# A change to a kernel

A Trainium2 kernel in Tile. Each change is traced through the code before it is run; then its result is given, and at the end why.

## The inputs

From the reference program:

~~~python
D_MODEL = 1024
BATCH = 1
SEQ = 512
DEPTH = 1
GRID_W = 64
CTX_LEN = 256
N_HEADS = 4
D_KEY = D_MODEL // 2
D_VAL = D_MODEL
HEAD_K = D_KEY // N_HEADS
HEAD_V = D_VAL // N_HEADS
DECAY_RANK = 16
DECAY_TAU = 16.0
CHUNK = 64
D_CONV = D_MODEL
CONV_W = 3
D_FF = ((-(-8 * D_MODEL // 3)) + 255) // 256 * 256
EPS = 1e-6
IN_SPLITS = (D_KEY, D_KEY, D_VAL, D_VAL, 2 * DECAY_RANK, D_CONV, D_CONV, D_CONV, D_MODEL, D_MODEL)
N_IN = sum(IN_SPLITS)
kernel_name = "hybrid_gla_shortconv_dit_block"
_drawn_inputs = setup_inputs
def setup_inputs(seed: int = 0) -> dict:
    key = jax.random.key(seed)
    ks = jax.random.split(key, 20)
    nrm = lambda k, shape, s: jax.random.normal(k, shape, jnp.float32) * s
    return {
        "x": nrm(ks[0], (BATCH, SEQ, D_MODEL), 1.0),
        "c": nrm(ks[1], (BATCH, D_MODEL), 1.0),
        "ctx": nrm(ks[2], (BATCH, CTX_LEN, D_MODEL), 1.0),
        "c_ctx": nrm(ks[3], (D_MODEL,), 1.0),
        "w_ada": nrm(ks[4], (DEPTH, D_MODEL, 6 * D_MODEL), 0.5 * D_MODEL ** -0.5),
        "b_ada": nrm(ks[5], (DEPTH, 6 * D_MODEL), 0.01),
        "g_mix": 1.0 + nrm(ks[6], (DEPTH, D_MODEL), 0.02),
        "w_in": nrm(ks[7], (DEPTH, D_MODEL, N_IN), D_MODEL ** -0.5),
        "w_dec_up": nrm(ks[8], (DEPTH, 2, DECAY_RANK, D_KEY), DECAY_RANK ** -0.5),
        "b_dec": nrm(ks[9], (DEPTH, 2, D_KEY), 0.1),
        "g_head": 1.0 + nrm(ks[10], (DEPTH, HEAD_V), 0.02),
        "w_gla_out": nrm(ks[11], (DEPTH, D_VAL, D_MODEL), D_VAL ** -0.5),
        "w_conv": nrm(ks[12], (DEPTH, CONV_W, D_CONV), CONV_W ** -0.5),
        "w_conv_out": nrm(ks[13], (DEPTH, D_CONV, D_MODEL), D_CONV ** -0.5),
        "w_mix_out": nrm(ks[14], (DEPTH, D_MODEL, D_MODEL), D_MODEL ** -0.5),
        "g_ffn": 1.0 + nrm(ks[15], (DEPTH, D_MODEL), 0.02),
        "w_ffn_in": nrm(ks[16], (DEPTH, D_MODEL, 2 * D_FF), D_MODEL ** -0.5),
        "w_ffn_out": nrm(ks[17], (DEPTH, D_FF, D_MODEL), D_FF ** -0.5),
        "g_final": 1.0 + nrm(ks[18], (D_MODEL,), 0.02),
    }
def setup_inputs(seed=0):
    import zlib
    import numpy as np
    out = dict(_drawn_inputs(seed))
    spreads = {}
    factors = {'ctx': 14.554,
     'c_ctx': 22.611,
     'b_ada': 4.45,
     'g_mix': 6.622,
     'w_dec_up': 3.214,
     'b_dec': 64.0,
     'g_head': 176.717,
     'g_ffn': 64.0,
     'g_final': 23.818}
    for name, (base, spread) in spreads.items():
        noise = np.random.default_rng([zlib.crc32(name.encode()), seed]).standard_normal(out[name].shape)
        drawn = base * np.exp(spread * noise) if base else spread * noise
        out[name] = __import__('jax').numpy.asarray(drawn.astype(out[name].dtype))
    for name, factor in factors.items():
        out[name] = (out[name] * factor).astype(out[name].dtype)
    return out
~~~

## The kernel

This version passes the check below. Parts that the changes do not touch are left out, as marked.

~~~python
from contextlib import ExitStack
import concourse.bass as bass
import concourse.tile as tile
from concourse import mybir
from concourse._compat import with_exitstack
from concourse.masks import make_identity
F32 = mybir.dt.float32
F32R = mybir.dt.float32r
BF16 = mybir.dt.bfloat16
U8 = mybir.dt.uint8
AF = mybir.ActivationFunctionType
ALU = mybir.AluOpType
PSUM = bass.MemoryType.PSUM
P = 128
D = 1024
KT = D // P
T = 512
TC = 256
NT = T // P
NC_ = TC // P
H = 4
HV = 256
CH = 64
DFF = 2816
FT = DFF // P
EPS = 1e-6
INV_TAU = 1.0 / 16.0
QSCALE = 128.0 ** -0.5
ORDER0 = "17 B 3 B 4 B 6 B 9 B 1 F0 5 B 1 kt0 1 A 4 F1 kv0 4 kt1 1 A 1 A 2 kv1 3 A 3 o 8 A 13 ot"
ORDER = "10 B 1 B 2 B 6 B 9 B 4 B F0 17 kt0 F1 A 2 kv0 2 kt1 11 kv1 A A 1 A A 2 o 33 ot"
ORDER3 = "3 B 4 B 3 B 12 B 4 B B 9 F1 F0 11 kt0 5 kv0 2 kt1 11 kv1 13 o 10 ot"
CQ, CK, CV, CG, CD = 0, 512, 1024, 2048, 3072
CCB, CCC, CCH, CGA, CGB = 3104, 4128, 5152, 6176, 7200
R_GM, R_GF, R_BA, R_GH, R_BD, R_WC, R_N = 0, 8, 16, 64, 66, 74, 98
@with_exitstack
def hybrid_block(ctx: ExitStack, tc: tile.TileContext, x, c, ctxt, c_ctx, w_ada, b_ada, g_mix, w_in,
                 w_dec_up, b_dec, g_head, w_gla_out, w_conv, w_conv_out, w_mix_out, g_ffn,
                 w_ffn_in, w_ffn_out, g_final, out):
    nc = tc.nc
    x, ctxt, out = x[0], ctxt[0], out[0]
    w_ada, w_in, w_gla_out, w_conv_out, w_mix_out = (w[0] for w in (w_ada, w_in, w_gla_out, w_conv_out, w_mix_out))
    w_ffn_in, w_ffn_out = w_ffn_in[0], w_ffn_out[0]
    cst = ctx.enter_context(tc.tile_pool(name="cst", bufs=1))
    wp = ctx.enter_context(tc.tile_pool(name="wp", bufs=3))
    up = ctx.enter_context(tc.tile_pool(name="up", bufs=1))
    sm = ctx.enter_context(tc.tile_pool(name="sm", bufs=4))
    ps = ctx.enter_context(tc.tile_pool(name="ps", bufs=8, space=PSUM))
    NU = 10
    NX = 29
    G3 = 4
    def u2(name, dt=F32, shape=(P, 512)):
        return up.tile(list(shape), dt, tag="u2", name=name, bufs=NU)
    def uv(name, dt=F32, shape=(P, 512)):
        return up.tile(list(shape), dt, tag="uv", name=name, bufs=6)
    def hbig(name):
        t = [up.tile([P, 4, T], F32R, tag="hb", name=f"{name}{i}", bufs=4) for i in range(4)]
        return t[:2], t[2:]
    def uh(name, dt=F32, shape=(P, 512)):
        return up.tile(list(shape), dt, tag="uh", name=name, bufs=8)
    def uo(name, dt=F32, shape=(P, 512)):
        return up.tile(list(shape), dt, tag="uo", name=name, bufs=8)
    def ux(name, dt=F32, shape=(P, 512)):
        return ep.tile(list(shape), dt, tag="ux", name=name, bufs=NX)
    def bank(name, shape=(P, 512)):
        return ps.tile(list(shape), F32, tag="ps", name=name, bufs=3)
    def gbank(name, shape=(P, 512)):
        return ps.tile(list(shape), F32, tag="pg", name=name, bufs=5)
    pinned = [False]
    def pin(ins):
        if pinned[0]:
            tc.keep_in_program_order(ins)
    class Pinned:
        def __init__(self, engine):
            self.engine = engine
        def __getattr__(self, op):
            return lambda *a, **k: pin(getattr(self.engine, op)(*a, **k))
    act_, dve = Pinned(nc.scalar), Pinned(nc.vector)
    def f32(ap):
        return ap.bitcast(F32)
    def split(src, hi, lo):
        act_.copy(hi, src)
        dve.tensor_sub(lo, src, f32(hi))
    def raw_unit(src, name):
        a, b = src.shape[0] // P, src.shape[1]
        r = wp.tile([P, a, b], F32, tag="raw", name=f"r_{name}", bufs=4)
        nc.sync.dma_start(r, src.rearrange("(a p) b -> p a b", p=P))
        return r
    def split_raw(r, name):
        shp = list(r.shape)
        hi = wp.tile(shp, F32R, tag="whi", name=f"h_{name}", bufs=4)
        lo = wp.tile(shp, F32R, tag="wlo", name=f"l_{name}", bufs=4)
        split(r, hi, lo)
        return hi, lo
    class Slab:
        def __init__(self, w, c0, n, name, k0=0, k1=KT):
            per = 1024 // n
            self.u = []
            for k in range(k0, k1, per):
                e = min(k + per, k1)
                hl = split_raw(raw_unit(w[k * P:e * P, c0:c0 + n], f"{name}_{k}"), f"{name}_{k}")
                self.u += [(hl, i) for i in range(e - k)]
            self.k0 = k0
        def at(self, k, cs):
            (hi, lo), i = self.u[k - self.k0]
            return hi[:, i, cs], lo[:, i, cs]
    def pe_pin(ins):
        if pinned[0]:
            tc.keep_in_program_order(ins)
    def mm(*a, **k):
        pe_pin(nc.tensor.matmul(*a, **k))
    def tr(*a):
        pe_pin(nc.tensor.transpose(*a))
    def mm3(o, a, b, start, stop):
        mm(o, a[0], b[0], start=start, stop=False)
        mm(o, a[0], b[1], start=False, stop=False)
        mm(o, a[1], b[0], start=False, stop=stop)
    def rstd_of(ss, n, width, name):
        r = sm.tile([P, n], F32, tag=f"rs{n}", name=f"rs_{name}")
        act_.activation(r, ss, AF.Sqrt, bias=eps, scale=1.0 / width)
        dve.reciprocal(r, r)
        return r
    hp = tc.alloc_tile_pool(name="hp", bufs=1)
    def token_load(i):
        if i < NT:
            xt = hp.tile([P, D], F32, tag="xt", name=f"xt{i}", bufs=4)
            nc.sync.dma_start(xt, x[i * P:(i + 1) * P, :])
        else:
            xt = wp.tile([P, D], F32, tag="raw", name=f"xt{i}", bufs=4)
            nc.sync.dma_start(xt, ctxt[(i - NT) * P:(i - NT + 1) * P, :])
        return xt
    c_rows = cst.tile([16, P], F32, name="c_rows")
    nc.sync.dma_start(c_rows[0:8, :], c.rearrange("o (r f) -> (o r) f", f=P))
    nc.sync.dma_start(c_rows[8:16, :], c_ctx.rearrange("(r f) -> r f", f=P))
    xts = [token_load(i) for i in range(NT)]
    ident = cst.tile([P, P], F32, name="ident")
    make_identity(nc, ident)
    vrow = u2("vrow")
    vec = cst.tile([P, R_N], F32, name="vec")
    def small_vectors(vs):
        for r0, src in vs:
            n = src.shape[1] // P
            for d in range(src.shape[0]):
                nc.sync.dma_start(vrow[r0 + d * n:r0 + (d + 1) * n, :P], src[d:d + 1, :].rearrange("o (r f) -> (o r) f", f=P))
    small_vectors(((R_GM, g_mix), (R_GF, g_ffn), (R_BA, b_ada)))
    eps = cst.tile([P, 1], F32, name="eps")
    nc.vector.memset(eps, EPS)
    ones = cst.tile([P, P], F32R, name="ones")
    smask = cst.tile([P, TC + T], BF16, name="smask")
    nc.vector.memset(smask, 1.0)
    nc.vector.memset(smask.rearrange("p (n c) -> p n c", c=CH)[:, :, 0:1], 0.0)
    zeros = cst.tile([P, T], BF16, name="zeros")
    nc.vector.memset(zeros, 0.0)
    masks = []
    for d in range(2):
        m = u2(f"m{d}")
        if d == 0:
            nc.vector.memset(m[:, P:2 * P], 1.0)
            nc.vector.tensor_copy(ones, m[:, P:2 * P])
        s = 1 if d == 0 else -1
        nc.gpsimd.memset(m, 1.0)
        nc.gpsimd.affine_select(out=m[:, :P], in_=m[:, :P], compare_op=ALU.is_ge, fill=0.0, base=0,
                                pattern=[[s, P]], channel_multiplier=-s)
        mk = cst.tile([P, NT, P], U8, name=f"mask{d}")
        for s_ in range(NT):
            nc.vector.tensor_copy(mk[:, s_, :], m[:, :P])
        masks.append(mk)
    TP = []
    for d in range(2):
        t = cst.tile([P, NT, P], F32, name=f"TP{d}")
        nc.vector.memset(t, 0.0)
        TP.append(t)
    cps = bank("cps")
    nc.tensor.transpose(cps[:, :16], c_rows, ident[:16, :16])
    c2 = cst.tile([P, 16], F32, name="c2")
    nc.scalar.activation(c2, cps[:, :16], AF.Silu)
    root = sm.tile([P, 1], F32, tag="ss", name="root")
    nc.scalar.activation(root, c2[:, 0:1], AF.Sqrt, bias=eps, scale=0.0)
    c2v = c2.rearrange("p (s k) -> p k s", s=2)
    cw = u2("cw", F32, (P, KT, 32))
    nc.vector.memset(cw, 0.0)
    nc.vector.tensor_copy(cw[:, :, 0:2], c2v)
    sel = hp.tile([P, 2], F32, name="sel")
    nc.vector.tensor_add(sel, ident[:, 0:2], ident[:, 32:34])
    for g_ in (64, 96):
        nc.vector.tensor_add(sel, sel, ident[:, g_:g_ + 2])
    xsT = hp.tile([P, KT, T], F32, name="xsT")
    def normed(i, xt):
        junk = u2(f"junk{i}", BF16, (P, D))
        ss = sm.tile([P, 1], F32, tag="ss", name=f"ss{i}")
        act_.activation(junk, xt, AF.Square, accum_out=ss)
        dve.tensor_scalar_mul(xt, xt, rstd_of(ss, 1, D, f"x{i}"))
    def turn(i, xt, dst, j):
        for hh_ in range(2):
            tp = gbank(f"xtp{i}_{hh_}", (P, 4, P))
            for k in range(4):
                tr(tp[:, k, :], xt[:, (hh_ * 4 + k) * P:(hh_ * 4 + k + 1) * P], ident)
            (act_.copy if hh_ == 0 else dve.tensor_copy)(dst[hh_][:, :, j * P:(j + 1) * P], tp)
    modT = cst.tile([P, KT, 2, 2], F32, name="modT")
    gs = cst.tile([P, KT, 2], F32, name="gs")
    def ada_load(p_):
        us = []
        src = w_ada[:, :2 * D].rearrange("(k p) (s f) -> p k s f", p=P, s=2)[:, :, :, p_ * 256:(p_ + 1) * 256]
        if p_ < 2:
            for k in range(0, KT, 2):
                if p_ == 0:
                    t = wp.tile([P, 2, 2, 256], F32, tag="raw", name=f"wa{p_}{k}", bufs=4)
                else:
                    t = hp.tile([P, 2, 2, 256], F32, tag="wa", name=f"wa{p_}{k}", bufs=4)
                for i in range(2):
                    nc.sync.dma_start(t[:, i], src[:, k + i])
                us += [t[:, i].rearrange("p s f -> p (s f)") for i in range(2)]
        else:
            for k in range(KT):
                t = (uh if p_ == 2 else uo)(f"wa{p_}{k}", F32, (P, 2, 256))
                nc.sync.dma_start(t, src[:, k])
                us.append(t.rearrange("p s f -> p (s f)"))
        return us
    def ada_rows(p_, us):
        rows = gbank(f"ada{p_}")
        for k in range(KT):
            g_ = 32 * (k % 4)
            mm(rows[g_:g_ + 32, :], cw[:, k, :], us[k], start=k < 4, stop=k >= KT - 4)
        rsb = u2(f"adar{p_}")
        dve.tensor_copy(rsb, rows)
        return rsb
    hhi, hlo = hbig("h")
    h = [(hhi[k // 4][:, k % 4, :], hlo[k // 4][:, k % 4, :]) for k in range(KT)]
    hc = []
    def mod_split(src, f, j, hi, lo):
        g_, sh = gs[:, f, j:j + 1], modT[:, f, 0, j:j + 1]
        act_.activation(hi, src, AF.Identity, scale=g_, bias=sh)
        dve.tensor_scalar(src, src, g_, sh, ALU.mult, ALU.add)
        dve.tensor_sub(lo, src, f32(hi))
    def mod_cols(p_, rsb):
        cp = gbank(f"adac{p_}")
        for i in range(4):
            mm(cp[:, 2 * i:2 * i + 2], rsb[:, i * P:(i + 1) * P], sel, start=True, stop=True)
        fs = slice(2 * p_, 2 * p_ + 2)
        ba = vec[:, R_BA:R_BA + 2 * KT].rearrange("p (s f) -> p f s", s=2)
        dve.tensor_tensor(modT[:, fs], cp[:, 0:8].rearrange("p (s f c) -> p f s c", f=2, s=2),
                          ba[:, fs, :].unsqueeze(3).broadcast_to([P, 2, 2, 2]), ALU.add)
        dve.scalar_tensor_tensor(gs[:, fs, :], modT[:, fs, 1, :], 1.0,
                                 vec[:, R_GM + 2 * p_:R_GM + 2 * p_ + 2].unsqueeze(2).broadcast_to([P, 2, 2]), ALU.add, ALU.mult)
    def modulate(f):
        mod_split(xsT[:, f, :], f, 0, *h[f])
    def wdu_load():
        wraw = u2("wraw")
        whi_ = u2("wdhi", F32R)
        for d in range(2):
            for r in range(4):
                nc.sync.dma_start(wraw[d * 64 + r * 16:d * 64 + r * 16 + 16, :], w_dec_up[0, d])
        return wraw, whi_
    def wdu_split(wraw, whi_):
        dve.tensor_copy(whi_, wraw)
        for d in range(2):
            a = d * 64
            dve.tensor_copy(wdu[a:a + 32, :], f32(whi_)[a:a + 32, :])
            dve.tensor_sub(wdu[a + 32:a + 64, :], wraw[a + 32:a + 64, :], f32(whi_)[a + 32:a + 64, :])
    wdu = cst.tile([P, 512], F32R, name="wdu")
    ddT = cst.tile([P, TC + T], F32R, name="ddT")
    def proj(slab, j, name, rhs=None, lo=0, n=T, o=None):
        o = bank(name) if o is None else o
        for _ in proj_steps(slab, j, o, rhs, lo, n):
            pass
        return o
    def proj_steps(slab, j, o, rhs=None, lo=0, n=T):
        rhs = rhs or h
        for k in range(KT):
            if k:
                yield
            mm3(o[:, lo:lo + n], slab.at(k, slice(j * P, (j + 1) * P)),
                (rhs[k][0][:, lo:lo + n], rhs[k][1][:, lo:lo + n]), k == 0, k == KT - 1)
    def run(steps):
        for _ in steps:
            pass
    pr = [dict(v=[None] * (NC_ + NT)) for _ in range(H)]
    stv = [u2(f"st{i}", F32, (P, 4, P)) for i in range(2)]
    def v_load(hd, q):
        return raw_unit(w_in[q * 512:(q + 1) * 512, CV + hd * HV:CV + (hd + 1) * HV], f"v{hd}_{q}")
    def v_split(hd, q, r):
        hi, lo = split_raw(r, f"v{hd}_{q}")
        pr[hd].setdefault("vw", []).extend((hi[:, i, :], lo[:, i, :]) for i in range(4))
    def kq_load(hd, q):
        t = wp.tile([P, 4, 256], F32, tag="raw", name=f"r_kq{hd}_{q}", bufs=4)
        nc.sync.dma_start(t[:, :, 0:P], w_in[q * 512:(q + 1) * 512, CK + hd * P:CK + (hd + 1) * P].rearrange("(a p) b -> p a b", p=P))
        nc.sync.dma_start(t[:, :, P:], w_in[q * 512:(q + 1) * 512, CQ + hd * P:CQ + (hd + 1) * P].rearrange("(a p) b -> p a b", p=P))
        return t
    def slab_split(store, key, q, r, name):
        if key not in store:
            store[key] = Slab.__new__(Slab)
            store[key].u, store[key].k0 = [], 0
        hl = split_raw(r, name)
        store[key].u += [(hl, i) for i in range(4)]
    def kq_split(hd, q, r):
        slab_split(pr[hd], "kq", q, r, f"kq{hd}_{q}")
    def v_tile(hd, i):
        units = pr[hd]["vw"]
        o = bank(f"v{hd}_{i}")
        for k in range(KT):
            yield
            a = hc[k] if i < NC_ else h[k]
            j = (i if i < NC_ else i - NC_) * P
            mm3(o[:, :HV], (a[0][:, j:j + P], a[1][:, j:j + P]), units[k], k == 0, k == KT - 1)
        v_done(hd, i, o)
    def v_done(hd, i, o):
        if i % 2 == 0:
            pr[hd]["vt", i // 2] = uv(f"v{hd}_{i // 2}", F32R, (P, 2, HV)), u2(f"vl{hd}_{i // 2}", F32R, (P, 2, HV))
        t = tuple(w_[:, i % 2, :] for w_ in pr[hd]["vt", i // 2])
        split(o[:, :HV], *t)
        pr[hd]["v"][i] = t
        if hd == 0:
            st = stv[i // 4][:, i % 4, :].rearrange("p (d m l r) -> p d m l r", d=2, m=2, l=2)
            ddr = o[:, HV:HV + 32].rearrange("p (d r) -> p d r", d=2)
            ddh = sm.tile([P, 2, 16], F32R, tag="ddh", name=f"ddh{i}", bufs=2)
            act_.copy(ddh, ddr)
            act_.copy(st[:, :, :, 0, :], f32(ddh).unsqueeze(2).broadcast_to([P, 2, 2, 16]))
            dve.tensor_tensor(st[:, :, :, 1, :], ddr.unsqueeze(2).broadcast_to([P, 2, 2, 16]),
                              f32(ddh).unsqueeze(2).broadcast_to([P, 2, 2, 16]), ALU.subtract)
    def k_tile(hd, ctx_):
        if "kT" not in pr[hd]:
            pr[hd]["kT"] = gp.tile([P, TC + T], F32, tag="kT", name=f"kT{hd}", bufs=2)
        kT = pr[hd]["kT"]
        if ctx_:
            o = bank(f"kc{hd}")
            yield
            yield from proj_steps(pr[hd]["kq"], 0, o, hc, 0, TC)
            act_.copy(kT[:, :TC], o[:, :TC])
        else:
            o = bank(f"kl{hd}")
            yield
            yield from proj_steps(pr[hd]["kq"], 0, o)
            act_.copy(kT[:, TC:], o)
    def q_tile(hd):
        o = bank(f"q{hd}")
        yield
        yield from proj_steps(pr[hd]["kq"], 1, o)
        pr[hd]["qT"] = gp.tile([P, T], F32, tag="qT", name=f"qT{hd}", bufs=2)
        dve.tensor_scalar_mul(pr[hd]["qT"], o, QSCALE)
    def ddt(a, e):
        tp = gbank(f"ddt{a}")
        for i in range(a, e):
            tr(tp[:, (i - a) * P:(i - a + 1) * P], stv[i // 4][:, i % 4, :], ident)
        dve.tensor_copy(ddT[:, a * P:e * P], tp[:, :(e - a) * P])
    NW = HV + 32
    def w0_load(p_):
        r = hp.tile([P, 2, NW + 256], F32, tag="wr", name=f"r_w0{p_}", bufs=3)
        for d0, c0, n in ((0, CV, HV), (HV, CD, 32), (NW, CK, P), (NW + P, CQ, P)):
            nc.sync.dma_start(r[:, :, d0:d0 + n], w_in[p_ * 256:(p_ + 1) * 256, c0:c0 + n].rearrange("(a p) b -> p a b", p=P))
        return r
    def w0_at(k, a, e):
        return tuple(w_[:, k % 2, a:e] for w_ in w0[k // 2])
    def gather_v(os, src, k, passes=False, base=0):
        if passes:
            for a, b in ((0, 0), (0, 1), (1, 0)):
                for i, o in enumerate(os, base):
                    mm(o[:, :NW], src[k][a][:, i * P:(i + 1) * P], w0_at(k, 0, NW)[b],
                       start=k == 0 and a + b == 0, stop=k == KT - 1 and a == 1)
            return
        for i, o in enumerate(os, base):
            mm3(o[:, :NW], tuple(w_[:, i * P:(i + 1) * P] for w_ in src[k]), w0_at(k, 0, NW), k == 0, k == KT - 1)
    def gather(o, c0, src, k, n=T):
        mm3(o[:, :n], w0_at(k, c0, c0 + P), tuple(w_[:, :n] for w_ in src[k]), k == 0, k == KT - 1)
    w0 = []
    def warm(n):
        for _ in range(n):
            mm(vo[0], zeros[:, :P], zeros, start=True, stop=True)
    vo = [bank(f"v0_{NC_}")]
    was, wrs = [], []
    for p_ in range(4):
        if p_:
            wrs.append(w0_load(p_))
        was.append(ada_load(p_))
        if p_ == 0:
            wrs.append(w0_load(p_))
        if p_ == 1:
            xcs = [token_load(NT + i) for i in range(NC_)]
    small_vectors(((R_GH, g_head), (R_BD, b_dec[0]), (R_WC, w_conv[0])))
    wdu_ = wdu_load()
    lat = (xsT[:, :4, :], xsT[:, 4:, :])
    pinned[0] = True
    normed(0, xts[0])
    for i in range(NT):
        if i + 1 < NT:
            normed(i + 1, xts[i + 1])
        turn(i, xts[i], lat, i)
    vps = bank("vps")
    tr(vps[:, :64], vrow[:64, :P], ident[:64, :64])
    dve.tensor_copy(vec[:, :64], vps[:, :64])
    rsb = ada_rows(0, was[0])
    warm(4)
    mod_cols(0, rsb)
    warm(6)
    def w0_split(p_):
        w0.append(split_raw(wrs[p_], f"w0{p_}"))
    def mod_lo(f):
        g_, sh = gs[:, f, 0:1], modT[:, f, 0, 0:1]
        src = xsT[:, f, :]
        dve.tensor_scalar(src, src, g_, sh, ALU.mult, ALU.add)
        dve.tensor_sub(h[f][1], src, f32(h[f][0]))
    w0.append(tuple(wp.tile([P, 2, NW + 256], F32R, tag=t, name=f"{t}_w00", bufs=4) for t in ("whi", "wlo")))
    act_.copy(w0[0][0], wrs[0])
    act_.activation(h[0][0], xsT[:, 0, :], AF.Identity, scale=gs[:, 0, 0:1], bias=modT[:, 0, 0, 0:1])
    dve.tensor_sub(w0[0][1], wrs[0], f32(w0[0][0]))
    mod_lo(0)
    modulate(1)
    vo += [(bank if i < 3 else gbank)(f"v0_{NC_ + i}") for i in range(1, NT)]
    ko, qo = gbank("kl0"), gbank("q0")
    def mod_ctx(f):
        t = uh(f"hc{f}", F32R, (P, 2, TC))
        mod_split(xcT[f // 4][:, f % 4, :], f, 1, t[:, 0, :], t[:, 1, :])
        hc.append((t[:, 0, :], t[:, 1, :]))
    def gather_kq(k):
        gather(ko, NW, h, k)
        gather(qo, NW + P, h, k)
    for k in range(KT):
        p_ = k // 2 + 1
        more = k % 2 == 1 and p_ < 4
        if more:
            w0_split(p_)
            gather_v(vo[:2], h, k)
            rsb = ada_rows(p_, was[p_])
            gather_kq(k - 1)
            mod_cols(p_, rsb)
            modulate(2 * p_)
            modulate(2 * p_ + 1)
            gather_v(vo[2:], h, k, base=2)
            if p_ > 1:
                for f in range(2 * p_ - 4 if p_ == 2 else 2 * p_ - 2, 2 * p_):
                    mod_ctx(f)
        else:
            gather_v(vo, h, k, passes=k == 0)
        if k % 2 or k >= 6:
            gather_kq(k)
        if k == 1:
            for i in range(NC_):
                normed(NT + i, xcs[i])
        if k == 2:
            xcT = [wp.tile([P, 4, TC], F32, tag="raw", name=f"xcT{i}", bufs=4) for i in range(2)]
            for i in range(NC_):
                turn(NT + i, xcs[i], xcT, i)
        if k == 6:
            for f in (6, 7):
                mod_ctx(f)
    hp.release()
    gp = tc.alloc_tile_pool(name="gp", bufs=1)
    og = []
    kT0 = pr[0]["kT"] = gp.tile([P, TC + T], F32, tag="kT", name="kT0", bufs=2)
    act_.copy(kT0[:, TC:], ko)
    pr[0]["qT"] = gp.tile([P, T], F32, tag="qT", name="qT0", bufs=2)
    dve.tensor_scalar_mul(pr[0]["qT"], qo, QSCALE)
    vc = [gbank(f"v0_{i}") for i in range(NC_)]
    kc = gbank("kc0")
    for i in range(NT):
        v_done(0, NC_ + i, vo[i])
    def head0_gather():
        for k in range(KT + 2):
            if k < KT:
                gather_v(vc, hc, k)
            if k >= 2:
                gather(kc, NW, hc, k - 2, TC)
            if k == 1:
                wdu_split(*wdu_)
            if k == KT - 1:
                ddt(NC_, NC_ + NT)
                vps2 = gbank("vps2")
                tr(vps2[:, :R_N], vrow[:R_N, :P], ident[:R_N, :R_N])
                dve.tensor_copy(vec[:, 64:], vps2[:, 64:R_N])
    def head0_ctx():
        for i in range(NC_):
            v_done(0, i, vc[i])
        act_.copy(kT0[:, :TC], kc[:, :TC])
    def g3(name, bufs):
        return gp.tile([P, TC + T], F32, tag="g3", name=name, bufs=bufs)
    NCH, NLC, NS = (TC + T) // CH, T // CH, (TC + T) // P
    orders = [list(range(NS)), [1, 0] + list(range(NS - 1, NC_ - 1, -1))]
    def decays(hd):
        t1s, las, bs = [], [], []
        for d in range(2):
            bd = vec[:, R_BD + d * H + hd:R_BD + d * H + hd + 1]
            t1, la = g3(f"t1_{hd}{d}", G3), g3(f"la_{hd}{d}", G3)
            for (o0, n_) in ((0, TC), (TC, T)):
                z = gbank(f"z{hd}{d}{o0}")
                mm(z[:, :n_], wdu[d * 64:(d + 1) * 64, hd * P:(hd + 1) * P], ddT[d * 64:(d + 1) * 64, o0:o0 + n_],
                                 start=True, stop=True)
                act_.activation(t1[:, o0:o0 + n_], z[:, :n_], AF.Abs, bias=bd)
                dve.tensor_scalar(la[:, o0:o0 + n_], z[:, :n_], bd, 0.0, ALU.add, ALU.min)
            t1s.append(t1)
            las.append(la)
            yield
        for d in range(2):
            act_.activation(t1s[d], t1s[d], AF.Exp, scale=-1.0)
        yield
        for d in range(2):
            act_.activation(t1s[d], t1s[d], AF.Ln, bias=1.0)
            dve.tensor_sub(las[d], t1s[d], las[d])
            b = g3(f"b_{hd}{d}", G3)
            if d == 0:
                dve.tensor_tensor_scan(b, smask, las[d], 0.0, ALU.mult, ALU.add)
            else:
                dve.tensor_tensor_scan(b[:, ::-1], smask, las[d][:, ::-1], 0.0, ALU.mult, ALU.add)
            bs.append(b)
            if d == 0:
                yield
        pr[hd]["b"] = bs
    def scaled(hd):
        kT, qT = pr[hd]["kT"], pr[hd]["qT"]
        pr[hd].update(parts=[], k2s=[None, None], q2s=[None, None], decs=[None, None], kts=[None, None], states=[{}, {}])
        def first(d):
            bc = pr[hd]["b"][d].rearrange("p (n c) -> p n c", c=CH)
            mid, last = (CH // 2 - 1, CH - 1) if d == 0 else (CH // 2, 0)
            lat = bc[:, TC // CH:, :]
            X1 = gp.tile([P, NLC, CH], F32, tag="g2", name=f"X1_{hd}{d}", bufs=6)
            dve.tensor_tensor(X1, lat, lat[:, :, mid:mid + 1].broadcast_to([P, NLC, CH]), ALU.subtract)
            k2 = g3(f"k2_{hd}{d}", G3)
            dve.tensor_tensor(k2.rearrange("p (n c) -> p n c", c=CH), bc, bc[:, :, last:last + 1].broadcast_to([P, NCH, CH]), ALU.subtract)
            return bc[:, :, last], X1.rearrange("p n c -> p (n c)"), k2
        def exps1(d, X1):
            q1 = gp.tile([P, T], F32, tag="g2", name=f"q1_{hd}{d}", bufs=6)
            k1 = gp.tile([P, T], F32, tag="g2", name=f"k1_{hd}{d}", bufs=6)
            act_.activation(q1, X1, AF.Exp, scale=-INV_TAU)
            act_.activation(k1, X1, AF.Exp, scale=INV_TAU)
            return q1, k1
        def exps2(d, ends, k2):
            q2 = gp.tile([P, T], F32, tag="g2", name=f"q2_{hd}{d}", bufs=6)
            act_.activation(q2, pr[hd]["b"][d][:, TC:], AF.Exp, scale=-INV_TAU)
            act_.activation(k2, k2, AF.Exp, scale=INV_TAU)
            ed = sm.tile([P, NCH], F32, tag="ed", name=f"ed{hd}{d}")
            act_.activation(ed, ends, AF.Exp, scale=-INV_TAU)
            return q2, ed
        e0, X0, k20 = first(0)
        q10, k10 = exps1(0, X0)
        yield
        e1, X1, k21 = first(1)
        q20, ed0 = exps2(0, e0, k20)
        yield
        dve.tensor_mul(q10, q10, qT)
        dve.tensor_mul(k10, k10, kT[:, TC:])
        q11, k11 = exps1(1, X1)
        yield
        dve.tensor_mul(q20, q20, qT)
        dve.tensor_mul(k20, k20, kT)
        pr[hd]["parts"].append((q10, k10, q20, k20, ed0, 0, 1))
        q21, ed1 = exps2(1, e1, k21)
        yield
        dve.tensor_mul(q11, q11, qT)
        dve.tensor_mul(k11, k11, kT[:, TC:])
        yield
        dve.tensor_mul(q21, q21, qT)
        dve.tensor_mul(k21, k21, kT)
        pr[hd]["parts"].append((q11, k11, q21, k21, ed1, 1, 0))
    def scores(hd, d):
        q1, k1, q2, k2, ed, first_half, second_half = pr[hd]["parts"][d]
        F = gbank(f"F{hd}{d}", (P, NT, P))
        mm(F.rearrange("p s c -> p (s c)"), zeros[:, :P], zeros, start=True, stop=True)
        HC = CH // 2
# ... lines 556 to 573 left out
        dec = sm.tile([P, NS], F32, tag="dec", name=f"dec{hd}{d}")
# ... lines 575 to 578 left out
    def keys(hd, d):
        kt = gp.tile([P, NS - 1, P], F32R, tag="kt", name=f"kt{hd}{d}", bufs=2)
        parts = []
        for a, e in ((0, 2), (2, NS - 1)):
            tp = gbank(f"kt{hd}{d}{a}", (P, 4, P))
            for i in range(a, e):
                s_ = orders[d][i]
                tr(tp[:, i - a, :], pr[hd]["k2s"][d][:, s_ * P:(s_ + 1) * P], ident)
            kl = u2(f"ktl{hd}{d}{a}", F32R, (P, e - a, P))
            split(tp[:, :e - a, :], kt[:, a:e, :], kl)
            parts += [(kt[:, a + i, :], kl[:, i, :]) for i in range(e - a)]
        pr[hd]["kts"][d] = parts
    def recur(hd, d):
        v, kts, decs, states = (pr[hd][n] for n in ("v", "kts", "decs", "states"))
        S = None
        if d == 1:
            pf = gp.tile([P, T], F32, tag="g2", name=f"pf{hd}", bufs=6)
            dve.tensor_add(pf, TP[0].rearrange("p s c -> p (s c)"), TP[1].rearrange("p s c -> p (s c)"))
            pr[hd]["pf"] = [gp.tile([P, T], F32R, tag="g2", name=f"pf{i}{hd}", bufs=6) for i in "hl"]
            split(pf, *pr[hd]["pf"])
        kv = [gbank(f"kv{hd}{d}{i}", (P, 2, HV)) for i in range(3)]
        for i, s_ in enumerate(orders[d][:-1]):
            mm3(kv[i // 2][:, i % 2, :], kts[d][i], v[s_], True, True)
        for i, s_ in enumerate(orders[d][:-1]):
            Sn = gp.tile([P, HV], F32, tag="S", name=f"S{hd}{d}{s_}", bufs=9)
            if S is None:
                dve.tensor_copy(Sn, kv[i // 2][:, i % 2, :])
            else:
                dve.scalar_tensor_tensor(Sn, S, decs[d][:, s_:s_ + 1], kv[i // 2][:, i % 2, :], ALU.mult, ALU.add)
            S = Sn
            states[d][orders[d][i + 1]] = S
    def outputs(hd):
        v, q2s, states = (pr[hd][n] for n in ("v", "q2s", "states"))
        pf = pr[hd]["pf"]
        ss = sm.tile([P, NT], F32, tag="sso", name=f"sso{hd}")
        ops = []
        for s_ in range(NT):
            sl = slice(s_ * P, (s_ + 1) * P)
            if s_ % 2 == 0:
                ob = gbank(f"o{hd}{s_}", (P, 2, HV))
            o = ob[:, s_ % 2, :]
            mm3(o, tuple(w_[:, sl] for w_ in pf), v[NC_ + s_], True, False)
            for d in range(2):
                mm(o, q2s[d][:, sl], states[d][NC_ + s_], start=False, stop=d == 1)
            ops.append(o)
        for s_ in range(NT):
            junk = gp.tile([P, HV], F32, tag="junk", name=f"ju{hd}{s_}")
            act_.activation(junk, ops[s_], AF.Square, accum_out=ss[:, s_:s_ + 1])
        pr[hd]["o"] = ops, rstd_of(ss, NT, HV, f"o{hd}")
    def turned(hd):
        ops, r = pr[hd]["o"]
        ot = [gbank(f"ot{hd}{j}") for j in range(2)]
        for s_ in range(NT):
            on = gp.tile([P, HV], F32, tag="on", name=f"on{hd}{s_}", bufs=2)
            act_.mul(on, ops[s_], r[:, s_:s_ + 1])
            for j in range(2):
                tr(ot[j][:, s_ * P:(s_ + 1) * P], on[:, j * P:(j + 1) * P], ident)
        for j in range(2):
            t = uo(f"og{hd}{j}")
            dve.tensor_scalar_mul(t, ot[j], vec[:, R_GH + j:R_GH + j + 1])
            og.append(t)
    mg = [None] * KT
    slabs = {}
    def g_tile(hd, j):
        o = bank(f"g{hd}_{j}")
        yield
        yield from proj_steps(slabs["g", hd], j, o)
        t = gp.tile([P, T], F32, tag="sg", name=f"sg{hd}_{j}", bufs=3)
        if hd == 0:
            dve.tensor_copy(t, o)
            g_open.append((j, t))
            return
        for i, t_ in g_open:
            act_.activation(t_, t_, AF.Silu)
            dve.tensor_mul(og[i], og[i], t_)
        g_open.clear()
        act_.activation(t, o, AF.Silu)
        dve.tensor_mul(og[2 * hd + j], og[2 * hd + j], t)
    g_open = []
    def gb_tile(p_, j):
        o = bank(f"gb{p_}{j}")
        yield
        yield from proj_steps(slabs["gb", p_], j, o)
        mg[2 * p_ + j] = uh(f"m{p_}{j}")
        act_.activation(mg[2 * p_ + j], o, AF.Sigmoid)
    G_ORDER = [("g", 1), ("g", 2), ("gb", 0), ("gb", 1), ("gb", 2), ("g", 3), ("gb", 3)]
    queue = [("g", 0, q) for q in range(2)] + [(a, n_, q) for n_ in range(1, H) for a in ("v", "kq") for q in range(2)] + [(a, n_, q) for a, n_ in G_ORDER for q in range(2)]
    loaded = []
    def load_unit():
        if len(loaded) < len(queue):
            a, n_, q = queue[len(loaded)]
            if a == "v":
                r = v_load(n_, q)
            elif a == "kq":
                r = kq_load(n_, q)
            else:
                c0 = (CG if a == "g" else CGB) + n_ * 256
                r = raw_unit(w_in[q * 512:(q + 1) * 512, c0:c0 + 256], f"{a}{n_}_{q}")
            loaded.append(r)
    splits = [0]
    def split_unit():
        i = splits[0]
        splits[0] += 1
        a, n_, q = queue[i]
        if a == "v":
            v_split(n_, q, loaded[i])
        elif a == "kq":
            kq_split(n_, q, loaded[i])
        else:
            slab_split(slabs, (a, n_), q, loaded[i], f"{a}{n_}_{q}")
        load_unit()
    def fills(hd):
        if hd < 0:
            for j in range(2):
                yield from g_tile(0, j)
        elif hd + 1 < H:
            n_ = hd + 1
            for i in range(NC_ + NT):
                yield from v_tile(n_, i)
            for t in (k_tile(n_, True), k_tile(n_, False), q_tile(n_)):
                yield from t
        else:
            for a, p_ in G_ORDER:
                for j in range(2):
                    yield from (g_tile if a == "g" else gb_tile)(p_, j)
    for _ in range(4):
        load_unit()
    stages = {hd: dict(A=decays(hd), B=scaled(hd)) for hd in range(H)}
    head0_gather()
    split_unit()
    split_unit()
    head0_ctx()
    SPLITS0 = (5, 9)
    SPLITS = (3, 34, 60, 61)
    SPLITS1 = (25, 34, 60, 61)
    SPLITS3 = (8, 15, 24, 29, 42, 46, 48, 58, 71, 76, 79, 96)
    work, nwork = fills(-1), 0
    def fill(n, hd):
        nonlocal nwork
        for _ in range(n):
            if nwork in (SPLITS0 if hd < 0 else SPLITS1 if hd == 0 else SPLITS if hd + 1 < H else SPLITS3):
                split_unit()
            next(work, None)
            nwork += 1
    fill(4, -1)
    ddt(0, NC_)
    for _ in range(2):
        next(stages[0]["A"])
    fill(5, -1)
    next(stages[0]["A"])
    fill(8, -1)
    run(stages[0]["A"])
    for hd in range(H):
        work, nwork = fills(hd), 0
        for p_ in ((ORDER0 if hd == 0 else ORDER) if hd + 1 < H else ORDER3).split():
            if p_ == "A":
                if hd + 1 < H:
                    next(stages[hd + 1]["A"], None)
            elif p_ == "B":
                next(stages[hd]["B"], None)
            elif p_ in ("ot", "o"):
                (turned if p_ == "ot" else outputs)(hd)
            elif p_[0] in "Fk":
                dict(F=scores, kt=keys, kv=recur)[p_[:-1]](hd, int(p_[-1]))
            else:
                fill(int(p_), hd)
        if hd + 1 < H:
            run(stages[hd + 1]["A"])
            fill(73 - nwork, hd)
    fill(113 - nwork, H - 1)
    pinned[0] = False
    gp.release()
    ep = ctx.enter_context(tc.tile_pool(name="ep", bufs=1))
    mod2 = cst.tile([P, KT], F32, name="mod2")
    gates = {}
    ada_todo = [(2, q) for q in range(4)] + [(3, q) for q in range(4)] + [(4, q) for q in range(4)] + [(5, q) for q in range(4)]
    ada_open = []
    def ada_tick():
        for m, q, acc in ada_open:
            o = gbank(f"ad{m}{q}")
            if m != 3:
                for i in range(2):
                    nc.tensor.matmul(o[:, :256], ones, acc[:, i, :], start=i == 0, stop=i == 1)
                g_ = gates[m][q // 2][:, (q % 2) * 256:(q % 2 + 1) * 256]
# ... lines 763 to 773 left out
        if m != 3 and q == 0:
            gates[m] = [u2(f"gt{m}{i}") for i in range(2)]
            for i in range(2):
                nc.sync.dma_start(gates[m][i], b_ada[0, m * D + i * 512:m * D + (i + 1) * 512].partition_broadcast(P))
        acc = u2(f"acc{m}{q}", F32, (P, 256))
        for z in range(2):
            c0 = m * D + q * 256
            w_ = raw_unit(w_ada[z * 512:(z + 1) * 512, c0:c0 + 256], f"wa{m}{q}_{z}")
            for k in range(4):
                ck = c2[:, z * 4 + k:z * 4 + k + 1]
# ... lines 784 to 792 left out
    ROWS, GW = T // CH, 64
    cu = []
    for pr in range(KT // 2):
        ada_tick()
        sl_ = Slab(w_in, CCC + pr * 256, 256, f"cc{pr}")
        ccs = []
        for j in range(2):
# ... lines 800 to 803 left out
        ada_tick()
        sl_ = Slab(w_in, CCH + pr * 256, 256, f"ch{pr}")
        ucs = []
        for j in range(2):
# ... lines 808 to 817 left out
        ada_tick()
        sl_ = Slab(w_in, CCB + pr * 256, 256, f"cb{pr}")
        for j in range(2):
            o = proj(sl_, j, f"cb{pr}{j}")
# ... lines 822 to 827 left out
    def branch_gate(pr):
        sl_ = Slab(w_in, CGA + pr * 256, 256, f"ga{pr}")
        for j in range(2):
            o = proj(sl_, j, f"ga{pr}{j}")
            sas[pr, j] = ux(f"sa{pr}{j}")
            nc.scalar.activation(sas[pr, j], o, AF.Sigmoid)
# ... lines 834 to 861 left out
    for i in range(2):
        gf = uo(f"gf{i}")
        nc.sync.dma_start(gf, g_ffn[0, i * 512:(i + 1) * 512].partition_broadcast(P))
        nc.vector.scalar_tensor_tensor(gates[4][i], gates[4][i], 1.0, gf, ALU.add, ALU.mult)
    x1 = []
    for t in range(NT):
        xt = [uo(f"x1_{t}{i}") for i in range(2)]
        for i in range(2):
            nc.sync.dma_start(xt[i], x[t * P:(t + 1) * P, i * 512:(i + 1) * 512])
        x1.append(xt)
    sso = cst.tile([P, NT, 2], F32, name="ssm")
    h2h, h2l = hbig("h2")
    h2 = [(h2h[k // 4][:, k % 4, :], h2l[k // 4][:, k % 4, :]) for k in range(KT)]
    xgs = {}
    def scale2(t):
        ss = sm.tile([P, 1], F32, tag="ss", name=f"s2_{t}")
        dve.tensor_add(ss, sso[:, t, 0:1], sso[:, t, 1:2])
        r = rstd_of(ss, 1, D, f"f{t}")
        return lambda: gained2(t, r)
    def gained2(t, r):
        for q in range(2):
            xgs[t, q] = u2(f"xg{t}{q}")
            dve.scalar_tensor_tensor(xgs[t, q], x1[t][q], r, gates[4][q], ALU.mult, ALU.mult)
    tps = {}
    def turn2(t):
        for q in range(2):
            tp = tps[t, q] = (gbank if t < 2 else bank)(f"x1t{t}{q}", (P, 4, P))
            for k in range(4):
                tr(tp[:, k, :], xgs[t, q][:, k * P:(k + 1) * P], ident)
    def add2(t, q):
        tmp = tps[t, q, 0] = u2(f"h2t{t}{q}", F32, (P, 4, P))
        dve.tensor_tensor(tmp, tps[t, q], mod2[:, 4 * q:4 * q + 4].unsqueeze(2).broadcast_to([P, 4, P]), ALU.add)
    def split2(t, q):
        split(tps[t, q, 0], h2h[q][:, :, t * P:(t + 1) * P], h2l[q][:, :, t * P:(t + 1) * P])
    def shift2(t):
        for q in range(2):
            tmp = tps[t, q, 0] = u2(f"h2t{t}{q}", F32, (P, 4, P))
            for k in range(4):
                act_.activation(tmp[:, k, :], tps[t, q][:, k, :], AF.Identity, bias=mod2[:, 4 * q + k:4 * q + k + 1])
            split2(t, q)
    def residual(t, ch, o):
        tmp = u2(f"mt{ch}{t}")
        dve.tensor_mul(tmp, o, gates[2][ch])
        dve.tensor_add(x1[t][ch], x1[t][ch], tmp)
        act_.activation(tmp, x1[t][ch], AF.Square, accum_out=sso[:, t, ch:ch + 1])
    def mix(t, ch, sl_, after=None):
        o = bank(f"mx{ch}{t}")
        for k in range(KT):
            mm3(o, tuple(a[:, t * P:(t + 1) * P] for a in me[k]), sl_.at(k, slice(0, 512)), k == 0, k == KT - 1)
            if after and k in after:
                after[k]()
        return o
# ... lines 914 to 918 left out
    raws = {}
    for a, c0 in (("fa", 0), ("fb", DFF)):
        for q in range(2):
            raws[a, q] = raw_unit(w_ffn_in[q * 512:(q + 1) * 512, c0:c0 + 256], f"{a}0_{q * 4}")
    ff0 = {}
    def ff_split(a, q):
        slab_split(ff0, a, q, raws[a, q], f"{a}0_{q * 4}")
    def steps_of(t):
        if t < NT - 1:
            return None
        def a1():
            add2(1, 0)
            ff_split("fa", 0)
            split2(1, 0)
        def a3():
            add2(1, 1)
            ff_split("fa", 1)
            split2(1, 1)
        def a5():
            gains[2]()
            ff_split("fb", 0)
# ... lines 940 to 955 left out
    for pr in range(FT // 2):
        if pr == 0:
            todo = [(ff0["fa"], 0), (ff0["fa"], 1), (ff0["fb"], 0), (ff0["fb"], 1)]
            obs = [gbank(f"f{pr}{i}") for i in range(4)]
            for c0 in (0, 256):
                for i, ((sl_, j), o) in enumerate(zip(todo, obs)):
                    proj(sl_, j, "", rhs=h2, lo=c0, n=256, o=o)
                    if c0 == 0 and i in (0, 2):
                        turn2(2 + i // 2)
                        shift2(2 + i // 2)
# ... lines 966 to 980 left out
    for i in range(2):
        nc.sync.dma_start(gfb[i], g_final[i * 512:(i + 1) * 512].partition_broadcast(P))
    sso = cst.tile([P, NT, 3], F32, name="ssf")
    KL = 14
    for ch in range(2):
# ... lines 986 to 991 left out
        for k, t, (o, a, e, _) in steps:
            mm3(o[:, :e - a], tuple(w_[:, t * P:(t + 1) * P] for w_ in act[k]), sl_.at(k, slice(a, e)), k == 0, k == FT - 1)
        for t in range(NT):
# ... lines 995 to 1002 left out
            else:
                ss = sm.tile([P, 1], F32, tag="ss", name=f"sf{t}")
# ... lines 1005 to 1010 left out
                for i in range(2):
                    nc.sync.dma_start(out[t * P:(t + 1) * P, i * 512:(i + 1) * 512], x1[t][i])
_INS = ["x", "c", "ctx", "c_ctx", "w_ada", "b_ada", "g_mix", "w_in", "w_dec_up", "b_dec", "g_head", "w_gla_out",
        "w_conv", "w_conv_out", "w_mix_out", "g_ffn", "w_ffn_in", "w_ffn_out", "g_final"]
_OUTS = [((1, 512, 1024), "float32")]
def kernel(**inputs):
# ... lines 1017 to 1023 left out
    for name in _INS:
        a = _np.ascontiguousarray(inputs[name])
        arrays[f"in_{name}_dram"] = a
        args.append(nc.dram_tensor(f"in_{name}_dram", a.shape, _mybir.dt.from_np(a.dtype), kind="ExternalInput").ap())
    for i, (shape, dtype) in enumerate(_OUTS):
        dt = _mybir.dt.from_np(_np.dtype(dtype))
        args.append(nc.dram_tensor(f"out_{i}_dram", shape, dt, kind="ExternalOutput").ap())
# ... lines 1031 to 1035 left out
~~~

## The check

Each version is built for the chip and then run in the instruction-level simulator with its race detector on. The run must end, and the outputs must be finite and agree with the reference within bounds. A version can fail by a data race, a semaphore race, a deadlock, NaN or inf, wrong values, a read of memory that it has not written, or a refusal by the build. The simulator fills memory that was never written with NaN and refuses most reads of bytes that still belong to an earlier tile. Tile gives a tile its slot at its first write; tiles of one tag take their slots in the order in which the code first writes them, while other ready work may be reordered; a deadlock over slots is found when the kernel is built.

## Change 1, to the kernel above

~~~diff
--- before.py
+++ after.py
@@ -120,13 +120,11 @@
         dve.reciprocal(r, r)
         return r
     hp = tc.alloc_tile_pool(name="hp", bufs=1)
+    def queue_pin(ins):
+        tc.keep_in_program_order(ins)
     def token_load(i):
-        if i < NT:
-            xt = hp.tile([P, D], F32, tag="xt", name=f"xt{i}", bufs=4)
-            nc.sync.dma_start(xt, x[i * P:(i + 1) * P, :])
-        else:
-            xt = wp.tile([P, D], F32, tag="raw", name=f"xt{i}", bufs=4)
-            nc.sync.dma_start(xt, ctxt[(i - NT) * P:(i - NT + 1) * P, :])
+        xt = hp.tile([P, D], F32, tag="xt", name=f"xt{i}", bufs=4)
+        queue_pin(nc.sync.dma_start(xt, x[i * P:(i + 1) * P, :] if i < NT else ctxt[(i - NT) * P:(i - NT + 1) * P, :]))
         return xt
     c_rows = cst.tile([16, P], F32, name="c_rows")
     nc.sync.dma_start(c_rows[0:8, :], c.rearrange("o (r f) -> (o r) f", f=P))
@@ -207,12 +205,12 @@
                 else:
                     t = hp.tile([P, 2, 2, 256], F32, tag="wa", name=f"wa{p_}{k}", bufs=4)
                 for i in range(2):
-                    nc.sync.dma_start(t[:, i], src[:, k + i])
+                    queue_pin(nc.sync.dma_start(t[:, i], src[:, k + i]))
                 us += [t[:, i].rearrange("p s f -> p (s f)") for i in range(2)]
         else:
             for k in range(KT):
                 t = (uh if p_ == 2 else uo)(f"wa{p_}{k}", F32, (P, 2, 256))
-                nc.sync.dma_start(t, src[:, k])
+                queue_pin(nc.sync.dma_start(t, src[:, k]))
                 us.append(t.rearrange("p s f -> p (s f)"))
         return us
     def ada_rows(p_, us):
@@ -345,7 +343,7 @@
     def w0_load(p_):
         r = hp.tile([P, 2, NW + 256], F32, tag="wr", name=f"r_w0{p_}", bufs=3)
         for d0, c0, n in ((0, CV, HV), (HV, CD, 32), (NW, CK, P), (NW + P, CQ, P)):
-            nc.sync.dma_start(r[:, :, d0:d0 + n], w_in[p_ * 256:(p_ + 1) * 256, c0:c0 + n].rearrange("(a p) b -> p a b", p=P))
+            queue_pin(nc.sync.dma_start(r[:, :, d0:d0 + n], w_in[p_ * 256:(p_ + 1) * 256, c0:c0 + n].rearrange("(a p) b -> p a b", p=P)))
         return r
     def w0_at(k, a, e):
         return tuple(w_[:, k % 2, a:e] for w_ in w0[k // 2])
@@ -376,6 +374,8 @@
             xcs = [token_load(NT + i) for i in range(NC_)]
     small_vectors(((R_GH, g_head), (R_BD, b_dec[0]), (R_WC, w_conv[0])))
     wdu_ = wdu_load()
+    g0raw = [raw_unit(w_in[q * 512:(q + 1) * 512, CG:CG + 256], f"g0_{q}") for q in range(2)]
+    slabs = {}
     lat = (xsT[:, :4, :], xsT[:, 4:, :])
     pinned[0] = True
     normed(0, xts[0])
@@ -441,6 +441,7 @@
         if k == 6:
             for f in (6, 7):
                 mod_ctx(f)
+            wdu_split(*wdu_)
     hp.release()
     gp = tc.alloc_tile_pool(name="gp", bufs=1)
     og = []
@@ -458,8 +459,9 @@
                 gather_v(vc, hc, k)
             if k >= 2:
                 gather(kc, NW, hc, k - 2, TC)
-            if k == 1:
-                wdu_split(*wdu_)
+            if k in (4, 6):
+                q = k // 2 - 2
+                slab_split(slabs, ("g", 0), q, g0raw[q], f"g0_{q}")
             if k == KT - 1:
                 ddt(NC_, NC_ + NT)
                 vps2 = gbank("vps2")
@@ -638,7 +640,6 @@
             dve.tensor_scalar_mul(t, ot[j], vec[:, R_GH + j:R_GH + j + 1])
             og.append(t)
     mg = [None] * KT
-    slabs = {}
     def g_tile(hd, j):
         o = bank(f"g{hd}_{j}")
         yield
@@ -663,7 +664,7 @@
         act_.activation(mg[2 * p_ + j], o, AF.Sigmoid)
     G_ORDER = [("g", 1), ("g", 2), ("gb", 0), ("gb", 1), ("gb", 2), ("g", 3), ("gb", 3)]
     queue = [("g", 0, q) for q in range(2)] + [(a, n_, q) for n_ in range(1, H) for a in ("v", "kq") for q in range(2)] + [(a, n_, q) for a, n_ in G_ORDER for q in range(2)]
-    loaded = []
+    loaded = list(g0raw)
     def load_unit():
         if len(loaded) < len(queue):
             a, n_, q = queue[len(loaded)]
@@ -675,7 +676,7 @@
                 c0 = (CG if a == "g" else CGB) + n_ * 256
                 r = raw_unit(w_in[q * 512:(q + 1) * 512, c0:c0 + 256], f"{a}{n_}_{q}")
             loaded.append(r)
-    splits = [0]
+    splits = [2]
     def split_unit():
         i = splits[0]
         splits[0] += 1
@@ -701,12 +702,12 @@
             for a, p_ in G_ORDER:
                 for j in range(2):
                     yield from (g_tile if a == "g" else gb_tile)(p_, j)
-    for _ in range(4):
+    for _ in range(2):
         load_unit()
     stages = {hd: dict(A=decays(hd), B=scaled(hd)) for hd in range(H)}
     head0_gather()
-    split_unit()
-    split_unit()
+    load_unit()
+    load_unit()
     head0_ctx()
     SPLITS0 = (5, 9)
     SPLITS = (3, 34, 60, 61)
~~~

### Trace

1. Hunks in order.
   - `token_load`: ctx tokens move from `raw` (wp, 4 slots) to `xt` (hp, 4 slots); its DMA goes through the new `queue_pin`.
   - `ada_load`, `w0_load`: the same DMAs, now pinned on the sync queue.
   - `g0raw`: two `raw` tiles [P,4,256] loaded after `wdu_load`; `slabs` is created there.
   - `wdu_split` moves from `head0_gather` k == 1 to the main loop's k == 6 (`wdhi` in `u2`, `wdu`).
   - `head0_gather`, k in (4, 6): `slab_split` of g0 (`whi`, `wlo`, 4 slots each).
   - The later `slabs = {}` goes; `loaded` starts with two entries and `splits` at 2; load counts change from 4 to 2, and two `split_unit` become two `load_unit`.

2. Slots of `xt`. `xt0`..`xt3` fill the four slots; `xt4` and `xt5` come from `xcs = [token_load(NT + i) ...]` at p_ == 1. Can `xt4` wait on something behind it? It needs the last readers of `xt0`: `normed(0, ...)` and `turn(0, ...)`. Those need x0, `ident`, `eps` and `pg` banks; the act and dve order also puts `normed(1)` before `turn(0)`, which needs x1. All these loads stand before `xt4` on the queue. `xt5` needs `turn(1)`, behind `normed(2)`, needing x2, also earlier. No cycle. Shape [P, D] and the source rows `(i - NT) * P` are unchanged.

3. Pinned sync order: x0..x3, wa0, wr0, wr1, wa1, xt4, xt5, wr2, wa2, wr3, wa3. Tag `wr` has 3 slots, so wr3 waits for wr0's readers: `act_.copy(w0[0][0], wrs[0])` and `dve.tensor_sub(w0[0][1], wrs[0], ...)`. Ahead of them in engine order are `turn(3)`, the `vps` copy, `ada_rows(0)` and `mod_cols(0)`, needing wa0 and rows 0 to 63 of `vrow`. The wa0 loads precede wr3. The `vrow` loads come from the first `small_vectors`, before every `ada_load`, and wait on nothing from wr3. wa1 fills its own four `wa` tiles, wa2 the eight `uh` and wa3 the eight `uo`, all first uses. No pinned load waits on a consumer of a later pinned load.

4. Question: could unpinned `wdu_load` get stuck behind wr3? `wraw` precedes `junk0` in `u2`, and `normed(0)` writes `junk0`. If `wraw`'s DMA had to sit behind wr3, then `junk0` would wait for `wraw`, wr3 for wr0's split, and that split for `normed(0)`: a cycle. `wdu_load` still calls plain `nc.sync.dma_start`, not `queue_pin`, is ready once it has one of ten slots (vrow, m0, m1, cw precede it), and ready work may move ahead. It closes provided pinning holds back only pinned instructions of one engine. The helper's body is not printed, so this remains a limited risk. A chain across engines would also conflict with `xt4` waiting on the later `turn(0)`; the name and the existing per-engine pins speak for an order on one queue.

5. Tag `raw`, in first-write order: four wa0 tiles, g0_0, g0_1, xcT0, xcT1, v1_0, v1_1, kq1_0, kq1_1. Formerly xt4 and xt5 occupied the place of g0_0 and g0_1. g0 and xcT need the four wa0 tiles, last read in `ada_rows(0)`, early on PE. xcT is written at k == 2, and g0's loads wait for nothing after that. v1_0 and v1_1 can take the xcT slots after `mod_ctx(7)` at k == 6, or g0's slots after the splits. The kq1 loads take the remaining two. Nothing needed by `head0_gather` depends on any of the later loads. Closed.

6. Tag `whi`/`wlo`: w00..w03 hold all four slots. The g0_0 split is called at k == 4 and needs one free. w0[0] serves k = 0, 1. `gather_v(vc, hc, k)` ends with it at k = 1; `gather(kc, NW, hc, k - 2, TC)` ends with it at loop k = 3. So its last read is issued before the k == 4 split. At k == 6, w0[1] is needed: its kc reads are at loop k = 4 and 5, also earlier. w0[2] is read until k = 7 and w0[3] until k = 9, and they keep their slots. Hence act and dve, pinned in order, wait only on PE work before them. Size: 1024 fp32 per partition against w0's 2 × 544 = 1088, so the slots do not grow.

7. Does PE in k = 4..9 wait on act or dve behind the split? `ddt(NC_, NC_ + NT)` reads `stv[...]` written by `v_done` before `head0_gather`. `pg` banks: ko, qo and vo[3] are drained by `act_.copy(kT0...)`, `qT` and `v_done`; then vc0, vc1, kc, ddt and vps2 use exactly five. The copies out of ddt and vps2 sit behind the splits on dve, but no PE read that frees w00 or w01 waits for them. No cycle.

8. Moved `wdu_split`. It reads `wraw`, loaded through 8 DMAs of 16 partitions each, covering all 128, and writes `whi_` before using it. The `wdu` rows are 0:32, 32:64, 64:96 and 96:128, so all are written before `decays`. In `u2` it now comes before the `vl0` and `st` tiles. At that point vrow, wraw and wdhi are live, with cw finished after `ada_rows(3)` at k == 5; ten slots suffice, and wraw and wdhi free sooner than formerly. `hp.release()` follows, yet none of these tiles is in hp.

9. Names and indices. `slab_split` is defined above `head0_gather`; q = 4 // 2 - 2 = 0 and 6 // 2 - 2 = 1. It fills `slabs["g", 0]` with 4 + 4 entries, and `Slab.at(k)` indexes u[0..7]. The K halves 0:512 and 512:1024 with columns CG:CG + 256 match what `load_unit` did for ("g", 0). `loaded` begins at length 2, so the first `load_unit` takes queue[2], the v1 unit; after four calls its length is 6. Formerly 4 loads plus 2 inside `split_unit` gave 6, with `splits` at 2. Both counts agree, so SPLITS0 and later splits see the same units.

10. hp lifetime: xt4 and xt5 are read by `normed` at k == 1 and `turn` at k == 2, before `hp.release()`. Tile's dependencies carry the reuse by gp. xcT is fully written by the two turns, 128 columns each, before `mod_ctx` at k = 3.

11. DMA order: the Trainium skill's DMA page warns that one queue orders issue, not completion. No consumer relies on the pins for data; each read is tracked by its tile's semaphore, and each reused slot waits on its release.

12. The riskiest access is xt4's pinned load into the slot of xt0; it closes on `turn(i, xts[i], lat, i)`, which needs no pinned load behind it. The g0 split closes on `gather(kc, NW, hc, k - 2, TC)` ending w00 at k = 3. The residual danger is a build deadlock should pinning hold back unpinned DMAs. `ada_tick`, `kernel` and part of `scores` are left out and unaffected by the printed diff. The forecast is a pass.

Verdict before the run: it passes the check (chance of passing: 80 in 100).

### Result

The version passed the check.

## Why change 1 passed

A near version deadlocked:

~~~text
DeadlockException: Deadlock detected!
Tile h_g0_0_658 (needed by I-660, InstTensorCopy from kernel.py::76) is waiting for a slot of tag 'whi' of pool 'wp' (bufs=4); all of that tag's slots are held by h_w01_383, h_w02_487, h_w03_567, whi_w00_356.
Tile r_kq1_0_808 (needed by I-809, InstDMACopy from kernel.py::283) is waiting for a slot of tag 'raw' of pool 'wp' (bufs=4); all of that tag's slots are held by r_g0_0_245, r_g0_1_247, r_v1_0_723, r_v1_1_725.
Tile kc0_694 (needed by I-745, InstMatmult from kernel.py::110) is waiting for a slot of tag 'pg' of pool 'ps' (bufs=5); all of that tag's slots are held by kl0_369, q0_370, v0_0_692, v0_1_693, v0_5_368.
[cut]
~~~

From that version to this one:

~~~diff
--- before.py
+++ after.py
@@ -443,6 +443,4 @@
                 mod_ctx(f)
             wdu_split(*wdu_)
-            for q in range(2):
-                slab_split(slabs, ("g", 0), q, g0raw[q], f"g0_{q}")
     hp.release()
     gp = tc.alloc_tile_pool(name="gp", bufs=1)
@@ -462,4 +460,7 @@
             if k >= 2:
                 gather(kc, NW, hc, k - 2, TC)
+            if k in (4, 6):
+                q = k // 2 - 2
+                slab_split(slabs, ("g", 0), q, g0raw[q], f"g0_{q}")
             if k == KT - 1:
                 ddt(NC_, NC_ + NT)
~~~

The tightest place is the tag `whi` (and `wlo`), four slots, all held by `w00` to `w03` when the g0 split wants a fifth tile. `w00` covers k = 0 and 1, and its last reader is `gather(kc, NW, hc, k - 2, TC)` at loop k = 3. The lines `if k in (4, 6):` and `q = k // 2 - 2` put the first split after that read and the second after loop k = 5, the last read of `w01`. `head0_gather` itself also runs after `act_.copy(kT0[:, TC:], ko)`, the `qT` scaling and the `v_done` calls, so the pg banks can be freed.

The near version called both splits at k == 6 of the main loop, ahead of those drains and of all kc reads. Act and dve are pinned. `h_g0_0_658` waited for a `whi` slot; `w00` could not leave before its kc reads; `kc0_694` waited for a bank among `kl0_369`, `q0_370`, `v0_0_692`, `v0_1_693`, `v0_5_368`; and the copy that empties `kl0` stood behind the split on act. That closes the cycle. `r_kq1_0_808` likely is a consequence: the g0 raw tiles stay until they are split.

That a slot is given at first write comes from the stated check; that it is returned only after all accesses to its tile is how Tile releases tiles; the holders come from the message.

On a chip. No chip run of this version is shown, and a pass in the simulator leaves that open.

The trace in hindsight. The forecast was right. Step 6 decided it: it places the last `w00` read at loop k = 3, before the split at k == 4, and the `w01` reads at k = 4 and 5, before the split at k == 6. Step 7 adds the drains of `ko`, `qo` and `vo[3]`, whose banks the near version's message lists as still held (`kl0_369`, `q0_370`, `v0_5_368`). Recounting gives 1024 against 1088 elements, six loaded units and eight `wdu_load` DMAs, as written.



Step 4 rested on a guess about the pinning helper, whose body is not printed. The result shows that the build found no cycle through those DMAs; by the step's own argument it also speaks against a chain across engines, since `xt4` waits on the later `turn(0)`. Step 12 ranked `xt4` as the riskiest access, while the near version's deadlock lay in the g0 split that it put second.

To carry over. When a weight split is moved earlier on pinned engines, find the last read of the tile whose slot it takes, and check that neither that read nor the bank it needs waits on an instruction behind the split.
